# A change to a kernel

A Trainium2 kernel in Tile. Each change is traced through the code before it is run; then its result is given, and at the end why.

## The inputs

From the reference program:

~~~python
D_MODEL = 1024
BATCH = 1
SEQ = 512
DEPTH = 2
DEC_BATCH = 1
DEC_SEQ = 64
PAST_LEN = 256
CHUNK = 64
N_META = 16
RMS_EPS = 1e-6
N_HEADS = 8
HEAD_DIM = 64
ATTN_WIDTH = N_HEADS * HEAD_DIM
ROT_DIM = HEAD_DIM // 4
ROPE_THETA = 500000.0
IDX_HEADS = 4
IDX_DIM = 64
TOPK_MAX = 256
QBLOCK = 128
PAD_CHUNK = 2 ** 30
LRU_WIDTH = 512
LRU_BLOCKS = 8
LRU_BLOCK_DIM = LRU_WIDTH // LRU_BLOCKS
CONV_WIDTH = 4
LRU_C = 8.0
POOL_WIDTH = 512
POOL_WINDOWS = (2, 4, 8, 16)
POOL_GROUPS = 4
POOL_GROUP_DIM = POOL_WIDTH // POOL_GROUPS
POOL_HIST = 15
N_BRANCH = 3
BRANCH_WIDTH = 512
COL_SIZES = (ATTN_WIDTH, ATTN_WIDTH, ATTN_WIDTH, ATTN_WIDTH, IDX_HEADS * IDX_DIM, IDX_DIM, IDX_HEADS,
             LRU_WIDTH, LRU_WIDTH, POOL_WIDTH, POOL_WIDTH, N_BRANCH * D_MODEL)
N_IN = 4 * ATTN_WIDTH + IDX_HEADS * IDX_DIM + IDX_DIM + IDX_HEADS + 2 * LRU_WIDTH + 2 * POOL_WIDTH + N_BRANCH * D_MODEL
kernel_name = 'hybrid_dsa_rglru_pool_stream_step'
~~~

The reference program's inputs, by name, type and shape:

~~~text
x_prompt: float32 [1, 512, 1024]
x_sample: float32 [1, 64, 1024]
cache_k: float32 [2, 1, 256, 8, 64]
cache_v: float32 [2, 1, 256, 8, 64]
cache_kidx: float32 [2, 1, 256, 64]
state_conv: float32 [2, 1, 3, 512]
state_lru: float32 [2, 1, 512]
state_pool: float32 [2, 1, 15, 512]
meta_tokens: float32 [16, 1024]
norm_g: float32 [2, 1024]
w_in: float32 [2, 1024, 7492]
conv_w: float32 [2, 4, 512]
conv_b: float32 [2, 512]
lru_wa: float32 [2, 8, 64, 64]
lru_ba: float32 [2, 512]
lru_wx: float32 [2, 8, 64, 64]
lru_bx: float32 [2, 512]
lru_lambda: float32 [2, 512]
pool_w: float32 [2, 4, 128, 128]
pool_scale: float32 [2, 512]
w_branch_out: float32 [2, 3, 512, 1024]
w_out: float32 [2, 1024, 1024]
final_norm_g: float32 [1024]
~~~

## The kernel

This version passes the check below. Parts that the changes do not touch are left out, as marked.

~~~python
from contextlib import ExitStack
import numpy as np
import concourse.bacc as bacc
import concourse.bass as bass
import concourse.tile as tile
from concourse import mybir
from concourse.bass_utils import run_bass_kernel_spmd
F32 = mybir.dt.float32
F32R = mybir.dt.float32r
BF16 = mybir.dt.bfloat16
AF = mybir.ActivationFunctionType
ALU = mybir.AluOpType
L = 2
D = 1024
NM = 16
SEQ = 512
NP = NM + SEQ
NS = 64
NT = NP + NS
PAST = 256
NH = 8
EPS = 1e-6
MASKED = -3.0e38
TAKEN = -3.3e38
SWAP = [i ^ 8 if i < 16 else i for i in range(32)]
TILES = [(0, 128), (128, 128), (256, 128), (384, 128), (512, 80)]
NPRM = 112
O_CW, O_CB, O_BA, O_BX, O_LAM, O_PS, O_H0, O_CS, O_PH = 0, 16, 20, 24, 28, 32, 36, 40, 52
LOOK_DMA = 6
LOOK_SPLIT = 3
NRAW = 3
NSPL = 3
RATE_LRU = 0.4
RATE_ATT = 0.53
RATE_EARLY = 0.2
def dve(cols, ops):
    return cols / 0.96 + 150 * ops
class Side:
    def __init__(self, rate):
        self.rate = rate
        self.queues = []
        self.credit = 0.0
    def add(self, gen):
        self.queues.append(gen)
    def spend(self, ns):
        self.credit = self.credit + ns * self.rate if self.queues else 0.0
        while self.credit > 0 and self.queues:
            self.step()
    def step(self):
        try:
            self.credit -= next(self.queues[0])
        except StopIteration:
            self.queues.pop(0)
    def drain(self):
        while self.queues:
            self.step()
def build(ctx, tc, ap):
    nc = tc.nc
    pool = lambda name, bufs, **kw: ctx.enter_context(tc.tile_pool(name=name, bufs=bufs, **kw))
    const = pool("const", 1)
    lay = pool("lay", 1)
    xp = pool("xp", 1)
    big = pool("big", 3)
    yp = pool("yp", 1)
    wraw = pool("wraw", NRAW)
    wspl = pool("wspl", NSPL)
    tmp = pool("tmp", 1)
    ep = pool("ep", 3)
    sm = pool("sm", 6)
    lp = pool("lp", 2)
    psa = pool("psa", 3, space=bass.MemoryType.PSUM)
    psq = pool("psq", 2, space=bass.MemoryType.PSUM)
# ... lines 73 to 75 left out
    ident = const.tile([128, 128], F32)
    ones = const.tile([1, 128], F32)
    nc.gpsimd.memset(ones, 1.0)
    rope_c = const.tile([128, NT], F32)
    rope_s = const.tile([128, NT], F32)
    rcnt = const.tile([128, 4, 15], F32)
    prm = const.tile([128, L, NPRM], F32)
    mhalf = const.tile([128, 1], F32)
    nc.gpsimd.memset(mhalf, -0.5)
    vrem = const.tile([128, 4, 4, 128], F32)
    qiz = const.tile([128, 4, 128], F32)
    nc.gpsimd.memset(qiz, 0.0)
    hb = const.tile([128, L, 8], F32)
    psh = const.tile([128, L, 4], F32)
    sp = const.tile([128, 2, L, 4], F32)
    def setup_params():
        nc.vector.tensor_scalar(hb, prm[:, :, O_BA:O_BA + 8], 0.5, None, op0=ALU.mult)
        nc.vector.tensor_scalar(psh, prm[:, :, O_PS:O_PS + 4], 0.5, None, op0=ALU.mult)
        lam = prm[:, :, O_LAM:O_LAM + 4]
        t = [const.tile([128, L, 4], F32, name=f"spt{i}") for i in range(6)]
        nc.vector.scalar_tensor_tensor(t[0], lam, -1.0, lam, op0=ALU.mult, op1=ALU.max)
        nc.scalar.activation(t[1], t[0], AF.Exp, scale=-1.0)
        nc.vector.tensor_scalar(t[2], t[1], 2.0, None, op0=ALU.add)
        nc.vector.reciprocal(t[2], t[2])
        nc.vector.tensor_mul(t[2], t[2], t[1])
        nc.vector.tensor_mul(t[3], t[2], t[2])
        nc.vector.tensor_scalar(t[4], t[3], 1.0 / 17, 1.0 / 15, op0=ALU.mult, op1=ALU.add)
        for n in (13, 11, 9, 7, 5, 3, 1):
            nc.vector.tensor_mul(t[4], t[4], t[3])
            nc.vector.tensor_scalar(t[4], t[4], 1.0 / n, None, op0=ALU.add)
        nc.vector.scalar_tensor_tensor(t[4], t[4], 2.0, t[2], op0=ALU.mult, op1=ALU.mult)
        nc.vector.tensor_scalar(t[5], lam, -1.0, 0.0, op0=ALU.mult, op1=ALU.max)
        nc.vector.tensor_add(t[4], t[4], t[5])
        nc.vector.tensor_scalar(sp[:, 0], t[4], 4.0, None, op0=ALU.mult)
        nc.vector.tensor_scalar(sp[:, 1], t[4], -4.0, None, op0=ALU.mult)
    side = Side(RATE_ATT)
    side_lru = Side(RATE_LRU)
    def spend(ns):
        side_lru.spend(ns)
        side.spend(ns)
    slots = []
    for l in range(L):
        def tchunk(src, ks):
            out = []
            for a, b in ks:
                out.append((src[:, a:b, :], (b - a) * src.shape[2]))
            return out
        s_v = [tchunk(ap["wv"][l], [(0, 4), (4, 8)]), tchunk(ap["wvk"][l], [(0, 3), (3, 6), (6, 8)])]
        s_c = [[(ap["wc"][l, i], 1024)] for i in range(54)]
        s_b = [[[(ap["wb"][l, b, i], 1024)] for i in range(4)] for b in range(3)]
        s_o = [tchunk(ap["wo"][l, i], [(0, 4), (4, 8)]) for i in range(4)]
        slots.append(dict(v=s_v, c=s_c, b=s_b, o=s_o))
    C_QI, C_K, C_Q, C_XB, C_GB, C_XC, C_GC, C_GA, C_GM = 0, 2, 6, 10, 14, 18, 22, 26, 30
# ... lines 129 to 152 left out
    def prefetch(i):
        while done[0] < min(i + LOOK_DMA, len(flat)):
            n = done[0]
            src, size = flat[n]
            r = wraw.tile([128, 1024], F32, name="wr")
# ... lines 158 to 163 left out
        while done[1] < min(i + LOOK_SPLIT, len(flat)):
            n = done[1]
            r, size = w_raw.pop(n), flat[n][1]
            h = wspl.tile([128, 1024], F32R, name="wh")
            lo = wspl.tile([128, 1024], F32R, name="wl")
# ... lines 169 to 172 left out
    def take(ch):
        i = first[id(ch)]
        prefetch(i + len(ch) - 1)
        return [(w_hi.pop(i + n), w_lo.pop(i + n), ch[n][1]) for n in range(len(ch))]
    XTAG = ["lpa", "lpa", "pt", "sc", "rel", "lxc", "lthr", "lthi", "la", "lT"]
    XPOOL = [lp, lp] + [tmp] * 8
    def x_tiles(pre):
        t = []
        for i in range(5):
            t.append([XPOOL[2 * i + h].tile([128, 512], F32, tag=XTAG[2 * i + h], name=f"x{pre}{i}{h}",
                                             **(dict(bufs=4) if i == 0 else {}))
                      for h in range(2)])
        return t
    x1 = dram.tile([NT, D], F32, name="x1")
    gb_t = {}
    def load_g(i):
        g = lay.tile([128, D], F32, name="gB", tag="gb")
        src = ap["gall"]
        nc.sync.dma_start(g, src[i:i + 1, :].broadcast_to([128, D]))
        gb_t[i] = g
    def sumsq(x, rows, ss, col, a, b):
        h = a // 512
        junk = psq.tile([128, 512], F32, name="junk", tag="qk")
        nc.scalar.activation(junk[:rows, :b - a], x[h][:rows, a - 512 * h:b - 512 * h], AF.Square,
                             accum_out=ss[:rows, col:col + 1])
    def rstd_of(ss, n, rows):
        r = sm.tile([128, 2], F32, name="rstd")
        nc.vector.tensor_scalar(r[:rows, 0:1], ss[:rows, 0:1], 1.0 / D, EPS, op0=ALU.mult, op1=ALU.add)
        for i in range(1, n):
            nc.vector.scalar_tensor_tensor(r[:rows, 0:1], ss[:rows, i:i + 1], 1.0 / D, r[:rows, 0:1],
                                           op0=ALU.mult, op1=ALU.add)
        nc.gpsimd.tensor_tensor(r[:rows, 1:2], r[:rows, 0:1], mhalf[:rows], op=ALU.pow)
        return r[:rows, 1:2]
    def norm_T(x, rows, col, rstd, g, xh, xl):
        for h in range(2):
            xs = ep.tile([128, 512], F32, name="xs", tag="e")
            nc.vector.scalar_tensor_tensor(xs[:rows], x[h][:rows], rstd, g[h][:rows], op0=ALU.mult, op1=ALU.mult)
            p = psm.tile([128, 4, 128], F32, name="pT", tag="ms")
            for k in range(4):
                nc.tensor.transpose(p[:, k, :rows], xs[:rows, k * 128:k * 128 + 128], ident[:rows, :rows])
            dh = xh[:, 4 * h:4 * h + 4, col:col + rows]
            nc.scalar.activation(dh, p[:, :, :rows], AF.Copy)
            nc.vector.tensor_sub(xl[:, 4 * h:4 * h + 4, col:col + rows], p[:, :, :rows], dh.bitcast(F32))
    def new_xn():
        return (xp.tile([128, 8, NT], F32R, name="xh"), xp.tile([128, 8, NT], F32R, name="xl"))
    def mm3(out, pairs):
        n = len(pairs)
        for i, (a, b) in enumerate(pairs):
            nc.tensor.matmul(out, lhsT=a, rhs=b, start=(i == 0), stop=(i == n - 1))
    def t_project(ch, cols, src, evac, tiles=TILES):
        w = take(ch)
        sh, sl = src
        for t, (c0, rows) in enumerate(tiles):
            p = psa.tile([128, 512], F32, name="acc", tag="acc")
            pairs, late = [], []
            k = 0
            for hi, lo, size in w:
                for kk in range(size // cols):
                    wh, wl = hi[:, kk * cols:(kk + 1) * cols], lo[:, kk * cols:(kk + 1) * cols]
                    a, b = sh[:, k, c0:c0 + rows], sl[:, k, c0:c0 + rows]
                    pairs += [(a, wh), (b, wh)]
                    late.append((a, wl))
                    k += 1
            mm3(p[:rows, :cols], pairs + late)
            evac(t, c0, rows, p)
            spend(24 * max(cols, 256) / 2.4)
    def c_project(ch, nk, src, pieces, evac, w=None, off=0, stride=128):
        if w is None:
            w = take(ch)
        hi, lo, _ = w[0]
        sh, sl = src
        for i, (c0, n) in enumerate(pieces):
            p = psa.tile([128, 512], F32, name="acc", tag="acc")
            pairs = []
            for k in range(nk):
                wh = hi[:, k * stride + off:k * stride + off + 128]
                wl = lo[:, k * stride + off:k * stride + off + 128]
                a, b = sh[:, k, c0:c0 + n], sl[:, k, c0:c0 + n]
                pairs += [(wh, a), (wh, b), (wl, a)]
            mm3(p[:, :n], pairs)
            evac(i, c0, n, p[:, :n])
            spend(3 * nk * n / 2.4)
    FULL = [(0, 296), (296, 296)]
    def layer(l, xn, x_src, last):
        xh, xl = xn
        s = slots[l]
        C0 = NM if last else 0
        half = (NT - C0) // 2
        PIECES = [(C0, half), (C0 + half, half)]
        NC = NT - C0
        QK_ = big.tile([128, 8 * NT + 256], F32, name="QK", tag="big")
        QK = QK_[:, :8 * NT].rearrange("p (t c) -> p t c", t=8)
        VE = 5 * 512 + 3 * NT
        VI = big.tile([128, VE + 768], F32, name="VI", tag="big")
        V = VI[:, :2560].rearrange("p (t c) -> p t c", t=5)
        QI = VI[:, 2560:VE].rearrange("p (t c) -> p t c", t=3)
        qz = [QK_[:, 8 * NT:].rearrange("p (t c) -> p t c", t=2),
              VI[:, VE:VE + 256].rearrange("p (t c) -> p t c", t=2)]
        qzs = VI[:, VE + 256:].rearrange("p (t c) -> p t c", t=4)
        CH = big.tile([128, 5208], F32, name="CH", tag="big")
        kc = CH[:, 0:1024].rearrange("p (t c) -> p t c", t=4)
        cv = CH[:, 1024:2048].rearrange("p (t c) -> p t c", t=2)
        kx = CH[:, 2048:2304]
        vs = CH[:, 2304:2816]
        XB = CH[:, 2816:2816 + 4 * 598].rearrange("p (g c) -> p g c", g=4)
        prl = prm[:, l]
        bd = lay.tile([128, 2, 4, 128], F32, name="bd", tag="gb")
        pw = lay.tile([128, 4, 128], F32, name="pw")
        def late_loads():
            if l == 0:
                nc.sync.dma_start(rope_s, ap["rope"][1])
                nc.sync.dma_start(rope_c, ap["rope"][0])
                nc.sync.dma_start(prm, ap["prm"])
                nc.sync.dma_start(rcnt, ap["rcnt"])
                setup_params()
                nc.gpsimd.memset(vrem, 0.0)
            nc.sync.dma_start(kx, ap["cxT"][l])
            nc.gpsimd.memset(bd, 0.0)
            nc.sync.dma_start(bd[0:64, :, :, 0:64], ap["lruw"][l, 0:64])
            nc.sync.dma_start(bd[64:128, :, :, 64:128], ap["lruw"][l, 64:128])
            nc.sync.dma_start(kc, ap["ckT"][l])
            nc.sync.dma_start(cv, ap["cv"][l])
            nc.sync.dma_start(pw, ap["poolw"][l])
            nc.gpsimd.memset(qz[0], 0.0)
            nc.gpsimd.memset(VI[:, VE:], 0.0)
            nc.gpsimd.memset(vs[64:128], 0.0)
            nc.gpsimd.memset(XB[:, :, 0:3], 0.0)
            nc.gpsimd.tensor_copy(XB[:, :, 531:534], prl[:, O_CS:O_CS + 12].rearrange("p (g c) -> p g c", g=4))
        wq = lay.tile([128, 5, 4], F32, name="wq")
        wqn = lay.tile([128, 4], F32, name="wqn")
        def rope(x, c0):
            r = x.shape[0]
            t = ep.tile([128, NT], F32, name="rt", tag="e")
            nc.vector.stream_shuffle(t[:r, c0:], x[:, c0:], SWAP)
            nc.gpsimd.tensor_tensor(t[:r, c0:], t[:r, c0:], rope_s[:r, c0:], op=ALU.mult)
            nc.gpsimd.tensor_tensor(x[:, c0:], x[:, c0:], rope_c[:r, c0:], op=ALU.mult)
            nc.vector.tensor_tensor(x[:, c0:], x[:, c0:], t[:r, c0:], op=ALU.add)
        def rotated(ch, dst, pieces):
            def ev(i, c0, n, p):
                nc.scalar.activation(dst[:, c0:c0 + n], p, AF.Copy)
            c_project(ch, 8, xn, pieces, ev)
            rope(dst, pieces[0][0])
        def indexer_keys():
            wt = ep.tile([4, NT], F32, name="wt", tag="e")
            wd = sm.tile([4, 128], F32, name="wd", bufs=1)
            def ev(t, c0, rows, p):
                ev_v(1)(t, c0, rows, p)
                st = sm.tile([128, 68], F32, name="kst", bufs=2)
                nc.scalar.activation(st[:rows], p[:rows, 256:324], AF.Copy)
                q = psm.tile([128, 4, 128], F32, name="pT", tag="ms")
                nc.tensor.transpose(q[:68, 0, :rows], st[:rows], ident[:rows, :rows])
                nc.scalar.activation(QI[0:64, 2, c0:c0 + rows], q[0:64, 0, :rows], AF.Copy)
                nc.scalar.activation(wt[:, c0:c0 + rows], q[64:68, 0, :rows], AF.Copy)
            t_project(s["v"][1], 324, xn, ev)
            rope(QI[0:64, 2], 0)
            nc.vector.tensor_copy(QI[64:128, 2], QI[0:64, 2])
            nc.sync.dma_start(ap["kx"][l], QI[0:64, 2])
            nc.gpsimd.tensor_copy(wd[:, 0:64], wt[:, NP:])
            nc.gpsimd.tensor_copy(wd[:, 64:128], wt[:, NP:])
            p = psm.tile([128, 4, 128], F32, name="pT", tag="ms")
            pw_ = p[:, 0, 0:20].rearrange("p (j h) -> p j h", j=5)
            for j in range(5):
                src = wd if j == 4 else wt[:, NM + 128 * j:NM + 128 * j + 128]
                nc.tensor.transpose(pw_[:, j], src, ident[0:4, 0:4])
            nc.scalar.activation(wq, pw_, AF.Copy)
            nc.scalar.activation(wqn, pw_[:, 0], AF.Copy, scale=-1.0)
        def out_rows(dst_p, dst_s, c0, rows, src):
            n = min(rows, NP - c0)
            nc.sync.dma_start(dst_p[c0:c0 + n], src[:n])
            if n < rows:
                nc.sync.dma_start(dst_s, src[n:rows])
        def ev_v(half_i):
            def f(t, c0, rows, p):
                a = slice(half_i * 256, half_i * 256 + 256)
                nc.scalar.activation(V[:rows, t, a], p[:rows, :256], AF.Copy)
                out_rows(ap["v_p"][l][:, a], ap["v_s"][l][:, a], c0, rows, V[:, t, a])
                if t == 4:
                    nc.sync.dma_start(vs[0:64, a], V[16:80, 4, a])
            return f
        bias = {}
        def kspan(j):
            w = NM + 128 * (j + 1)
            if w <= 512:
                return [(0, w)]
            return [(0, w // 2), (w // 2, w // 2)]
        def index(j):
            sample = j == 4
            rows = 128
            q0 = NP if sample else NM + 128 * j
            w = 320 if sample else NM + 128 * (j + 1)
            sc = tmp.tile([128, 528], F32, name="sc", tag="sc")
# ... lines 364 to 369 left out
            for h in range(4):
                q = qiz[:, h]
                for a, n in spans:
                    p = psq.tile([128, 512], F32, name="pq", tag="qk")
# ... lines 374 to 381 left out
                    else:
                        r = tmp.tile([128, 400], F32, name="rel", tag="rel")
# ... lines 384 to 387 left out
            if j == 0:
                lo = slice(64, 128)
                back = sc[lo, w - 1::-1]
                m8 = sm.tile([128, 8], F32, name="m8", bufs=2)
# ... lines 392 to 395 left out
                b = lp.tile([128, 528], BF16, name="bias", tag="bias")
# ... lines 397 to 401 left out
                return
            if not sample:
                nc.gpsimd.memset(sc[0:64, w - 64:w], MASKED)
            m8 = sm.tile([128, 8], F32, name="m8", bufs=2)
            for _ in range(10 if sample else 16):
                nc.vector.max(m8, sc[:, :w])
                nc.vector.match_replace(sc[:, :w], m8, sc[:, :w], TAKEN)
                yield dve(2 * w, 2) + 90
            b = lp.tile([128, 528], BF16, name="bias", tag="bias")
# ... lines 411 to 413 left out
        def attend(j):
            sample = j == 4
            q0 = NP if sample else NM + 128 * j
            nq = 64 if sample else 128
            w = 320 if sample else NM + 128 * (j + 1)
            wm = w if sample else w - 16
            spans = [(0, 320)] if sample else kspan(j)
            b = bias.pop(j)
            nb = 3 if sample else j + 1
            if sample:
                for o in (0, 64):
                    nc.gpsimd.tensor_copy(qzs[o:o + 64, :, o:o + 64], QK[o:o + 64, 0:4, NP:NT])
            else:
                prem = lp.tile([128, NH, 16], F32, name="prem", tag="prem")
            pvs = {}
            P = {}
            def val(i, u):
                c = slice(u * 128, u * 128 + 128)
                if sample:
                    return cv[:, i, c] if i < 2 else vs[:, c]
                return V[:, i, c]
            def logits(units):
                T, M = {}, {}
                if not sample:
                    i = units[0] // 2
                    for o in (0, 64):
                        nc.gpsimd.tensor_copy(qz[i % 2][o:o + 64, o // 64], QK[o:o + 64, i, q0:q0 + 128])
                for u in units:
                    T[u] = lp.tile([128, 528], F32, name="lpa", tag="lpa", bufs=4)
                    M[u] = sm.tile([128, 4], F32, name="mn")
                for i, (a, n) in enumerate(spans):
                    ps = {}
                    for u in units:
                        p = ps[u] = psq.tile([128, 512], F32, name="pq", tag="qk")
                        if sample:
                            nc.tensor.matmul(p[:, 0:256], lhsT=qzs[:, u], rhs=kc[:, u, :], start=True, stop=True)
                            nc.tensor.matmul(p[:, 256:320], lhsT=qzs[:, u], rhs=QK[:, 4 + u, NP:NT],
                                             start=True, stop=True)
                        else:
                            nc.tensor.matmul(p[:, :n], lhsT=qz[u // 2 % 2][:, u % 2], rhs=QK[:, 4 + u // 2, a:a + n],
                                             start=True, stop=True)
                    for u in units:
                        t, mn = T[u], M[u]
                        nc.vector.tensor_tensor_reduce(t[:, a:a + n], ps[u][:, :n], b[:, a:a + n], -0.125,
                                                       3.0e38 if i == 0 else mn[:, i - 1:i], ALU.add, ALU.min,
                                                       mn[:, i:i + 1])
                i = len(spans) - 1
                for u in units:
                    t, mn = T[u], M[u]
                    nc.scalar.activation(t[:, :w], t[:, :w], AF.Exp, bias=mn[:, i:i + 1], scale=-1.0,
                                         accum_out=mn[:, 2:3])
                    nc.vector.reciprocal(mn[:, 3:4], mn[:, 2:3])
                    nc.gpsimd.tensor_scalar(t[:, :wm], t[:, :wm], mn[:, 3:4], None, op0=ALU.mult)
                    if sample:
                        nc.gpsimd.memset(t[:, w:384], 0.0)
                    else:
                        nc.gpsimd.tensor_scalar(prem[:, u], t[:, wm:w], mn[:, 3:4], None, op0=ALU.mult)
                    P[u] = t
            def values(units):
                i = units[0] if sample else units[0] // 2
                pt = tmp.tile([128, 4, 2, 128], F32, name="pt", tag="pt")
                for n, u in enumerate(units):
                    t = P.pop(u)
                    ps = psm.tile([128, 4, 128], F32, name="pT", tag="ms")
                    for k in range(nb):
                        nc.tensor.transpose(ps[:, k], t[:, 128 * k:128 * k + 128], ident)
                    if u % 2:
                        nc.vector.tensor_copy(pt[:, :nb, n], ps[:, :nb])
                    else:
                        nc.scalar.activation(pt[:, :nb, n], ps[:, :nb], AF.Copy)
                if sample:
                    if i == 0:
                        pvs[0] = psv.tile([128, 4, 128], F32, name="pv", tag="pv")
                    for k in range(nb):
                        nc.tensor.matmul(pvs[0][:, i], lhsT=val(k, i), rhs=pt[:, k, 0], start=(k == 0),
                                         stop=(k == nb - 1))
                    return
                if i % 2 == 0:
                    pvs[i // 2] = psv.tile([128, 2, 2, 128], F32, name="pv", tag="pv")
                for k in range(nb):
                    nc.tensor.matmul(pvs[i // 2][:, i % 2], lhsT=val(k, i), rhs=pt[:, k],
                                     start=(k == 0 and i % 2 == 0), stop=(k == nb - 1), skip_group_check=True)
            def half(a):
                for n in range(2):
                    o = 64 * n
                    nc.scalar.activation(QK[o:o + 64, 2 * a:2 * a + 2, q0:q0 + 128], pvs[a][o:o + 64, :, n], AF.Copy)
            def rest():
                ps = psm.tile([128, 4, 128], F32, name="pT", tag="ms")
                nc.tensor.transpose(ps[:, 0], prem.rearrange("p h c -> p (h c)"), ident)
                pr = tmp.tile([128, 128], F32, name="pr", tag="pr")
                nc.scalar.activation(pr, ps[:, 0], AF.Copy)
                p = psm.tile([128, 4, 128], F32, name="pT", tag="ms")
                for i in range(4):
                    nc.tensor.matmul(p[:, i], lhsT=vrem[:, j, i], rhs=pr, start=True, stop=True)
                a = QK[:, 0:4, q0:q0 + 128]
                nc.vector.tensor_tensor(a, p, a, op=ALU.add)
            groups = [[u] for u in range(4)] if sample else [[2 * u, 2 * u + 1] for u in range(4)]
            for i in range(5):
                if i < 4:
                    logits(groups[i])
                    yield len(groups[i]) * (dve(w, len(spans)) + 160)
                if i > 0:
                    values(groups[i - 1])
                    if not sample and i % 2 == 0:
                        half(i // 2 - 1)
                    yield dve(128 * nb, 1)
            if sample:
                for o in (0, 64):
                    nc.scalar.activation(QK[o:o + 64, 0:4, NP:NT], pvs[0][o:o + 64, :, o:o + 64], AF.Copy)
            else:
                rest()
            yield 300
        def attend_meta():
            n = NM
            mx = sm.tile([128, 3, NH], F32, name="mx", bufs=1)
            lm = sm.tile([128, NH, NM], F32, name="lm", bufs=1)
            bc = lambda a, m: a.rearrange("p (h o) -> p h o", o=1).to_broadcast([n, m, n])
            for s in range(2):
                p = psq.tile([128, 512], F32, name="pq", tag="qk")
                pr = p[:n, :4 * n].rearrange("p (h c) -> p h c", h=4)
                o = 64 * s
                for h in range(4):
                    nc.tensor.matmul(pr[:, h], lhsT=QK[o:o + 64, h, :n], rhs=QK[o:o + 64, 4 + h, :n],
                                     start=True, stop=True)
                nc.vector.tensor_reduce(mx[:n, 0, 4 * s:4 * s + 4], pr, axis=mybir.AxisListType.X, op=ALU.max)
                nc.vector.tensor_tensor(lm[:n, 4 * s:4 * s + 4], pr, bc(mx[:n, 0, 4 * s:4 * s + 4], 4),
                                        op=ALU.subtract)
            yield 1700
            nc.scalar.activation(lm[:n], lm[:n], AF.Exp, scale=0.125)
            nc.vector.tensor_reduce(mx[:n, 1], lm[:n], axis=mybir.AxisListType.X, op=ALU.add)
            nc.vector.reciprocal(mx[:n, 2], mx[:n, 1])
            nc.vector.tensor_tensor(lm[:n], lm[:n], bc(mx[:n, 2], NH), op=ALU.mult)
            yield 1000
            ps = psm.tile([128, 4, 128], F32, name="pT", tag="ms")
            pm = ps[:n, 0, :].rearrange("p (h c) -> p h c", h=NH)
            for h in range(NH):
                nc.tensor.transpose(pm[:, h], lm[:n, h], ident[:n, :n])
            lt = sm.tile([128, NH, NM], F32, name="lt", bufs=1)
            nc.vector.tensor_copy(lt[:n], pm)
            pv = psv.tile([128, 4, 128], F32, name="pv", tag="pv")
            for h in range(NH):
                o = 64 * (h % 2)
                nc.tensor.matmul(pv[o:o + 64, h // 2, :n], lhsT=V[:n, 0, h * 64:h * 64 + 64],
                                 rhs=lt[:n, 4 * (h % 2) + h // 2], start=True, stop=True)
            nc.scalar.activation(QK[:, 0:4, 0:n], pv[:, :, :n], AF.Copy)
            yield 2000
        stl = lay.tile([128, 4, 8], F32, name="stl")
        stp = lay.tile([128, 4, 30], F32, name="stp")
        def ev_pad(dst, pad):
            def f(i, c0, n, p):
                a = min(n, NP - c0)
                nc.scalar.activation(dst[:, pad + c0:pad + c0 + a], p[:, :a], AF.Copy)
                if a < n:
                    o = 2 * pad + c0 + a
                    nc.scalar.activation(dst[:, o:o + n - a], p[:, a:n], AF.Copy)
            return f
        def lru(g):
            xb = XB[:, g]
            n = 595
            xc = tmp.tile([128, 622], F32, name="lxc", tag="lxc")
            cw = lambda j: prl[:, O_CW + 4 * j + g:O_CW + 4 * j + g + 1]
            nc.vector.tensor_scalar(xc[:, :n], xb[:, 0:n], cw(0), prl[:, O_CB + g:O_CB + g + 1],
                                    op0=ALU.mult, op1=ALU.add)
            yield 400
            for j in range(1, 4):
                nc.vector.scalar_tensor_tensor(xc[:, :n], xb[:, j:j + n], cw(j), xc[:, :n],
                                               op0=ALU.mult, op1=ALU.add)
                yield 690
            nc.gpsimd.tensor_copy(stl[:, g, 0:3], xb[:, 528:531])
            nc.gpsimd.tensor_copy(stl[:, g, 4:7], xb[:, 595:598])
            th = []
            for w in range(2):
                t = tmp.tile([128, 622], F32, name=("lthr", "lthi")[w], tag=("lthr", "lthi")[w])
                for a, m in ((0, 298), (298, 297)):
                    p = psm.tile([128, 512], F32, name="pg", tag="ms")
                    nc.tensor.matmul(p[:, :m], lhsT=bd[:, w, g], rhs=xc[:, a:a + m], start=True, stop=True)
                    nc.scalar.activation(t[:, a:a + m], p[:, :m], AF.Tanh, scale=0.5,
                                         bias=hb[:, l, 4 * w + g:4 * w + g + 1])
                th.append(t[:, :n])
                yield 700
            tr, ti = th
            la = tmp.tile([128, 622], F32, name="la", tag="la")[:, :n]
            lT = tmp.tile([128, 622], F32, name="lT", tag="lT")[:, :n]
            s4, n4 = sp[:, 0, l, g:g + 1], sp[:, 1, l, g:g + 1]
            nc.scalar.activation(la, tr, AF.Exp, scale=n4, bias=n4)
            nc.scalar.activation(lT, tr, AF.Tanh, scale=s4, bias=s4)
            nc.scalar.activation(tr, la, AF.Square)
            nc.vector.scalar_tensor_tensor(ti, ti, 1.0, xc[:, :n], op0=ALU.add, op1=ALU.mult)
            nc.vector.scalar_tensor_tensor(lT, tr, 1.0, lT, op0=ALU.add, op1=ALU.mult)
            yield 1400
            nc.scalar.activation(lT, lT, AF.Sqrt)
            nc.vector.scalar_tensor_tensor(lT, lT, 0.5, ti, op0=ALU.mult, op1=ALU.mult)
            yield 700
            nc.vector.tensor_tensor_scan(xb[:, 0:NP], la[:, 0:NP], lT[:, 0:NP], 0.0, ALU.mult, ALU.add)
            nc.vector.tensor_tensor_scan(xb[:, 531:595], la[:, 531:595], lT[:, 531:595],
                                         prl[:, O_H0 + g:O_H0 + g + 1], ALU.mult, ALU.add)
            nc.gpsimd.tensor_copy(stl[:, g, 3:4], xb[:, 527:528])
            nc.gpsimd.tensor_copy(stl[:, g, 7:8], xb[:, 594:595])
            yield 1300
            if g == 3:
                nc.sync.dma_start(ap["st_l"][l], stl)
        def last_values():
            for h in range(NH):
                c = 64 * (h % 2)
                nc.sync.dma_start(vrem[16 * h:16 * h + 16, :, h // 2, c:c + 64], V[0:16, 1:5, h * 64:h * 64 + 64])
        def new_y():
            return (yp.tile([128, 4, NT], F32R, name="yh"), yp.tile([128, 4, NT], F32R, name="yl"))
        def gate(ch):
            e = ep.tile([128, NT], F32, name="e", tag="e")
            def ev(i, c0, n, p):
                nc.scalar.activation(e[:, c0:c0 + n], p, AF.Tanh, scale=0.5)
                nc.vector.scalar_tensor_tensor(e[:, c0:c0 + n], e[:, c0:c0 + n], 1.0, p, op0=ALU.add, op1=ALU.mult)
            c_project(ch, 8, (xh, xl), PIECES, ev)
            return e
        def split_y(y, g, e):
            yh, yl = y
            nc.scalar.activation(yh[:, g, C0:], e[:, C0:], AF.Copy)
            nc.vector.tensor_sub(yl[:, g, C0:], e[:, C0:], yh[:, g, C0:].bitcast(F32))
        state = {}
        def mix(b, n, y):
            if n == 0:
                state["m"] = big.tile([128, 8, NT], F32, name="m", tag="big")
            if n == 2:
                state["mh"] = big.tile([128, 8, NT], F32R, name="mh", tag="big")
                state["ml"] = big.tile([128, 8, NT], F32R, name="ml", tag="big")
            m = state["m"]
            for i in range(4):
                es = []
                for j in (2 * i, 2 * i + 1):
                    e = ep.tile([128, NT], F32, name="e", tag="e")
                    def ev(_, c0, nn, p, e=e):
                        nc.scalar.activation(e[:, c0:c0 + nn], p, AF.Tanh, scale=0.5)
                    c_project(s["c"][C_GM + 8 * b + j], 8, (xh, xl), PIECES, ev)
                    es.append(e)
                w = take(s["b"][b][i])
                for jj in range(2):
                    j, e = 2 * i + jj, es[jj]
                    dst = m[:, j] if n == 0 else e
                    def ev(_, c0, nn, p, e=e, dst=dst):
                        nc.vector.scalar_tensor_tensor(dst[:, c0:c0 + nn], e[:, c0:c0 + nn], 1.0, p,
                                                       op0=ALU.add, op1=ALU.mult)
                    c_project(None, 4, y, PIECES, ev, w=w, off=128 * jj, stride=256)
                    if n == 1:
                        nc.gpsimd.tensor_tensor(m[:, j, C0:], m[:, j, C0:], e[:, C0:], op=ALU.add)
                    if n == 2:
                        nc.gpsimd.tensor_tensor(e[:, C0:], m[:, j, C0:], e[:, C0:], op=ALU.add)
                        mh, ml = state["mh"], state["ml"]
                        nc.scalar.activation(mh[:, j, C0:], e[:, C0:], AF.Copy, scale=0.5)
                        nc.vector.scalar_tensor_tensor(ml[:, j, C0:], e[:, C0:], 0.5, mh[:, j, C0:].bitcast(F32),
                                                       op0=ALU.mult, op1=ALU.subtract)
        def pool_group(g, xq, e, y):
# ... lines 665 to 667 left out
            for i in range(g + 1):
                d = 1 << i
                nxt = tmp.tile([128, 622], F32, name=tags[i % 2], tag=tags[i % 2])
                nc.vector.tensor_add(nxt[:, lo + d:622], cur[:, lo + d:622], cur[:, lo:622 - d])
                cur, lo = nxt, lo + d
            pl = tmp.tile([128, 622], F32, name="lthr", tag="lthr")
            nc.vector.scalar_tensor_tensor(pl[:, w - 1:NP], cur[:, 15 + w - 1:15 + NP], 1.0 / w,
                                           xq[:, 15 + w - 1:15 + NP], op0=ALU.mult, op1=ALU.subtract)
            nc.vector.scalar_tensor_tensor(pl[:, NP:NT], cur[:, 558:622], 1.0 / w, xq[:, 558:622],
                                           op0=ALU.mult, op1=ALU.subtract)
            nc.vector.tensor_mul(pl[:, 0:w - 1], cur[:, 15:15 + w - 1], rcnt[:, g, 0:w - 1])
# ... lines 679 to 681 left out
            for c0, n in PIECES:
                p = psm.tile([128, 512], F32, name="pg", tag="ms")
                nc.tensor.matmul(p[:, :n], lhsT=pw[:, g], rhs=pl[:, c0:c0 + n], start=True, stop=True)
                nc.vector.scalar_tensor_tensor(e[:, c0:c0 + n], p[:, :n], psh[:, l, g:g + 1], e[:, c0:c0 + n],
                                               op0=ALU.mult, op1=ALU.mult)
            split_y(y, g, e)
            if g == 3:
                nc.sync.dma_start(ap["st_p"][l], stp)
        t_project(s["v"][0], 256, xn, ev_v(0))
        late_loads()
        indexer_keys()
        last_values()
        for i in range(2):
            rotated(s["c"][C_QI + i], QI[:, i], FULL)
        side.rate = RATE_EARLY
        side.add(index(4))
        side.add(index(0))
        side.add(index(1))
        for g in range(4):
            c_project(s["c"][C_XB + g], 8, xn, FULL, ev_pad(XB[:, g], 3))
            side_lru.add(lru(g))
        for i in range(4):
            rotated(s["c"][C_K + i], QK[:, 4 + i], FULL)
        nc.sync.dma_start(ap["kT"][l], QK[:, 4:8])
        for i in range(4):
            rotated(s["c"][C_Q + i], QK[:, i], PIECES)
        side_lru.drain()
        side.rate = RATE_ATT
        if not last:
            side.add(attend_meta())
        side.add(attend(4))
        side.add(attend(0))
# ... lines 714 to 719 left out
        for g in range(4):
            e = gate(s["c"][C_GB + g])
            hg = XB[:, g]
            nc.vector.scalar_tensor_tensor(e[:, C0:NP], hg[:, C0:NP], 0.5, e[:, C0:NP], op0=ALU.mult, op1=ALU.mult)
            nc.vector.scalar_tensor_tensor(e[:, NP:NT], hg[:, 531:595], 0.5, e[:, NP:NT], op0=ALU.mult, op1=ALU.mult)
            split_y(y, g, e)
        mix(1, 0, y)
        y = new_y()
        for g in range(4):
            xq = tmp.tile([128, 622], F32, name="lxc", tag="lxc")
            nc.gpsimd.memset(xq[:, 0:15], 0.0)
            nc.gpsimd.tensor_copy(xq[:, 543:558], prl[:, O_PH + 15 * g:O_PH + 15 * g + 15])
            c_project(s["c"][C_XC + g], 8, xn, FULL, ev_pad(xq, 15))
            e = gate(s["c"][C_GC + g])
            pool_group(g, xq, e, y)
        mix(2, 1, y)
        side.drain()
        y = new_y()
        for g in range(4):
            e = gate(s["c"][C_GA + g])
            nc.vector.scalar_tensor_tensor(QK[:, g, C0:], QK[:, g, C0:], 0.5, e[:, C0:], op0=ALU.mult, op1=ALU.mult)
            split_y(y, g, QK[:, g])
        otiles = [(C0 + 128 * i, 128) for i in range(4)] + [(C0 + 512, NT - C0 - 512)]
        x = x_tiles("o")
        for t, (c0, rows) in enumerate(otiles):
            for h in range(2):
                nc.sync.dma_start(x[t][h][:rows], x_src[c0:c0 + rows, h * 512:h * 512 + 512])
        mix(0, 2, y)
        load_g(l + 1)
        g = gb_t[l + 1]
        ss = [sm.tile([128, 3], F32, name=f"ss{t}", bufs=1) for t in range(5)]
        nxt = None if last else new_xn()
        def ev_out(c):
            def f(t, c0, rows, p):
# ... lines 754 to 762 left out
                if c == 3:
                    r = rstd_of(ss[t], 3, rows)
                    if not last:
                        for h in range(2):
                            nc.sync.dma_start(x1[c0:c0 + rows, h * 512:h * 512 + 512], x[t][h][:rows])
                        norm_T(x[t], rows, c0, r, (g[:, 0:512], g[:, 512:1024]), *nxt)
                    else:
                        dst = ap["y_p"][128 * t:128 * t + rows] if t < 4 else ap["y_s"]
                        a, b = x[t][0][:rows], x[t][1][:rows]
                        nc.vector.scalar_tensor_tensor(b, b, r, g[:rows, 512:1024], op0=ALU.mult, op1=ALU.mult)
                        nc.sync.dma_start(dst[:, 512:1024], b)
                        nc.scalar.activation(a, a, AF.Copy, scale=r)
                        nc.sync.dma_start(dst[:, 0:512], a)
            return f
        for c in range(4):
# ... lines 778 to 781 left out
    def load_x(t):
        c0, rows = TILES[t]
        for h in range(2):
            nc.sync.dma_start(x[t][h][:rows], ap["xin"][c0:c0 + rows, h * 512:h * 512 + 512])
    load_x(0)
    g0 = gb_t[0] = lay.tile([128, D], F32, name="gB", tag="gb")
# ... lines 788 to 793 left out
    def warm(n):
        for _ in range(n):
            p = psa.tile([128, 512], F32, name="warm", tag="acc")
            nc.tensor.matmul(p[:, 0:256], lhsT=qiz[:, 0], rhs=qiz[:, 0:2], start=True, stop=True)
    warm(2)
    gp = []
    for h in range(2):
        p = psa.tile([128, 512], F32, name="gp", tag="acc")
# ... lines 802 to 804 left out
    for t, (c0, rows) in enumerate(TILES):
        ss = sm.tile([128, 3], F32, name=f"ss{t}", bufs=1)
# ... lines 807 to 839 left out
    def cols(lo, n, size):
        return w[..., lo:lo + n * size].reshape(L, 128, 8, n, size).transpose(0, 3, 1, 2, 4)
# ... lines 842 to 861 left out
OUTS = dict(y_p=(SEQ, D), y_s=(NS, D), v_p=(L, NP, 512), v_s=(L, NS, 512), kT=(L, 128, 4, NT), kx=(L, 64, NT),
            st_l=(L, 128, 4, 8), st_p=(L, 128, 4, 30))
def kernel(**inputs):
# ... lines 865 to 867 left out
    for k, v in arrays.items():
        ap[k] = nc.dram_tensor(k, v.shape, mybir.dt.from_np(v.dtype), kind="ExternalInput").ap()
    for k, s in OUTS.items():
        ap[k] = nc.dram_tensor(k, s, F32, kind="ExternalOutput").ap()
# ... lines 872 to 880 left out
    st = o["st_p"].transpose(0, 3, 2, 1).reshape(L, 1, 30, 512)
# ... lines 882 to 885 left out
~~~

## The check

Each version is built for the chip and then run in the instruction-level simulator with its race detector on. The run must end, and the outputs must be finite and agree with the reference within bounds. A version can fail by a data race, a semaphore race, a deadlock, NaN or inf, wrong values, a read of memory that it has not written, or a refusal by the build. The simulator fills memory that was never written with NaN and refuses most reads of bytes that still belong to an earlier tile. Tile gives a tile its slot at its first write; tiles of one tag take their slots in the order in which the code first writes them, while other ready work may be reordered; a deadlock over slots is found when the kernel is built.

## Change 1, to the kernel above

~~~diff
--- before.py
+++ after.py
@@ -82,7 +82,6 @@
     prm = const.tile([128, L, NPRM], F32)
     mhalf = const.tile([128, 1], F32)
     nc.gpsimd.memset(mhalf, -0.5)
-    vrem = const.tile([128, 4, 4, 128], F32)
     qiz = const.tile([128, 4, 128], F32)
     nc.gpsimd.memset(qiz, 0.0)
     hb = const.tile([128, L, 8], F32)
@@ -260,20 +259,21 @@
         half = (NT - C0) // 2
         PIECES = [(C0, half), (C0 + half, half)]
         NC = NT - C0
-        QK_ = big.tile([128, 8 * NT + 256], F32, name="QK", tag="big")
-        QK = QK_[:, :8 * NT].rearrange("p (t c) -> p t c", t=8)
+        Q = lay.tile([128, 4, NT], F32, name="Q")
+        KB = big.tile([128, 8 * NT + 4 * (NM + NS)], F32, name="KS", tag="big")
+        KS = KB[:, :8 * NT].bitcast(F32R).rearrange("p (t c) -> p t c", t=8)
+        KR = KB[:, 8 * NT:].rearrange("p (t c) -> p t c", t=4)
         VE = 5 * 512 + 3 * NT
-        VI = big.tile([128, VE + 768], F32, name="VI", tag="big")
+        VI = big.tile([128, VE + 512], F32, name="VI", tag="big")
         V = VI[:, :2560].rearrange("p (t c) -> p t c", t=5)
         QI = VI[:, 2560:VE].rearrange("p (t c) -> p t c", t=3)
-        qz = [QK_[:, 8 * NT:].rearrange("p (t c) -> p t c", t=2),
-              VI[:, VE:VE + 256].rearrange("p (t c) -> p t c", t=2)]
-        qzs = VI[:, VE + 256:].rearrange("p (t c) -> p t c", t=4)
+        qzs = VI[:, VE:].rearrange("p (t c) -> p t c", t=4)
         CH = big.tile([128, 5208], F32, name="CH", tag="big")
         kc = CH[:, 0:1024].rearrange("p (t c) -> p t c", t=4)
         cv = CH[:, 1024:2048].rearrange("p (t c) -> p t c", t=2)
         kx = CH[:, 2048:2304]
         vs = CH[:, 2304:2816]
+        vrem = CH[:, 0:2048].rearrange("p (j i c) -> p j i c", j=4, i=4)
         XB = CH[:, 2816:2816 + 4 * 598].rearrange("p (g c) -> p g c", g=4)
         prl = prm[:, l]
         bd = lay.tile([128, 2, 4, 128], F32, name="bd", tag="gb")
@@ -285,7 +285,6 @@
                 nc.sync.dma_start(prm, ap["prm"])
                 nc.sync.dma_start(rcnt, ap["rcnt"])
                 setup_params()
-                nc.gpsimd.memset(vrem, 0.0)
             nc.sync.dma_start(kx, ap["cxT"][l])
             nc.gpsimd.memset(bd, 0.0)
             nc.sync.dma_start(bd[0:64, :, :, 0:64], ap["lruw"][l, 0:64])
@@ -293,7 +292,6 @@
             nc.sync.dma_start(kc, ap["ckT"][l])
             nc.sync.dma_start(cv, ap["cv"][l])
             nc.sync.dma_start(pw, ap["poolw"][l])
-            nc.gpsimd.memset(qz[0], 0.0)
             nc.gpsimd.memset(VI[:, VE:], 0.0)
             nc.gpsimd.memset(vs[64:128], 0.0)
             nc.gpsimd.memset(XB[:, :, 0:3], 0.0)
@@ -312,12 +310,23 @@
                 nc.scalar.activation(dst[:, c0:c0 + n], p, AF.Copy)
             c_project(ch, 8, xn, pieces, ev)
             rope(dst, pieces[0][0])
+        def keys(i):
+            r = ep.tile([128, NT], F32, name="kr", tag="e")
+            rotated(s["c"][C_K + i], r, FULL)
+            nc.sync.dma_start(ap["kT"][l][:, i], r)
+            nc.gpsimd.tensor_copy(KR[:, i, 0:NM], r[:, 0:NM])
+            nc.gpsimd.tensor_copy(KR[:, i, NM:], r[:, NP:NT])
+            for n in range(2):
+                o, z = 64 * n, 64 - 64 * n
+                hi = KS[o:o + 64, 2 * i + n]
+                nc.scalar.activation(hi, r[o:o + 64], AF.Copy)
+                nc.vector.tensor_sub(KS[z:z + 64, 2 * i + n], r[o:o + 64], hi.bitcast(F32))
         def indexer_keys():
             wt = ep.tile([4, NT], F32, name="wt", tag="e")
             wd = sm.tile([4, 128], F32, name="wd", bufs=1)
             def ev(t, c0, rows, p):
                 ev_v(1)(t, c0, rows, p)
-                st = sm.tile([128, 68], F32, name="kst", bufs=2)
+                st = sm.tile([128, 68], F32, name="kst", bufs=1)
                 nc.scalar.activation(st[:rows], p[:rows, 256:324], AF.Copy)
                 q = psm.tile([128, 4, 128], F32, name="pT", tag="ms")
                 nc.tensor.transpose(q[:68, 0, :rows], st[:rows], ident[:rows, :rows])
@@ -422,10 +431,10 @@
             nb = 3 if sample else j + 1
             if sample:
                 for o in (0, 64):
-                    nc.gpsimd.tensor_copy(qzs[o:o + 64, :, o:o + 64], QK[o:o + 64, 0:4, NP:NT])
+                    nc.gpsimd.tensor_copy(qzs[o:o + 64, :, o:o + 64], Q[o:o + 64, :, NP:NT])
             else:
                 prem = lp.tile([128, NH, 16], F32, name="prem", tag="prem")
-            pvs = {}
+            pvs, qds = {}, {}
             P = {}
             def val(i, u):
                 c = slice(u * 128, u * 128 + 128)
@@ -434,10 +443,16 @@
                 return V[:, i, c]
             def logits(units):
                 T, M = {}, {}
-                if not sample:
-                    i = units[0] // 2
-                    for o in (0, 64):
-                        nc.gpsimd.tensor_copy(qz[i % 2][o:o + 64, o // 64], QK[o:o + 64, i, q0:q0 + 128])
+                if not sample and units[0] % 4 == 0:
+                    qd = qds[0] = tmp.tile([128, 2, 2, 2, 128], F32R, name="qd", tag="qd")
+                    for n in range(2):
+                        o, z = 64 * n, 64 - 64 * n
+                        q = Q[o:o + 64, units[0] // 2:units[0] // 2 + 2, q0:q0 + 128]
+                        hi = qd[o:o + 64, n, 0]
+                        nc.scalar.activation(hi, q, AF.Copy)
+                        nc.vector.tensor_sub(qd[o:o + 64, n, 1], q, hi.bitcast(F32))
+                        nc.scalar.activation(qd[z:z + 64, n, 0], q, AF.Copy)
+                        nc.vector.tensor_sub(qd[z:z + 64, n, 1], q, hi.bitcast(F32))
                 for u in units:
                     T[u] = lp.tile([128, 528], F32, name="lpa", tag="lpa", bufs=4)
                     M[u] = sm.tile([128, 4], F32, name="mn")
@@ -447,11 +462,12 @@
                         p = ps[u] = psq.tile([128, 512], F32, name="pq", tag="qk")
                         if sample:
                             nc.tensor.matmul(p[:, 0:256], lhsT=qzs[:, u], rhs=kc[:, u, :], start=True, stop=True)
-                            nc.tensor.matmul(p[:, 256:320], lhsT=qzs[:, u], rhs=QK[:, 4 + u, NP:NT],
+                            nc.tensor.matmul(p[:, 256:320], lhsT=qzs[:, u], rhs=KR[:, u, NM:],
                                              start=True, stop=True)
                         else:
-                            nc.tensor.matmul(p[:, :n], lhsT=qz[u // 2 % 2][:, u % 2], rhs=QK[:, 4 + u // 2, a:a + n],
-                                             start=True, stop=True)
+                            for k in range(2):
+                                nc.tensor.matmul(p[:, :n], lhsT=qds[0][:, u % 2, k, u // 2 % 2], rhs=KS[:, u, a:a + n],
+                                                 start=(k == 0), stop=(k == 1))
                     for u in units:
                         t, mn = T[u], M[u]
                         nc.vector.tensor_tensor_reduce(t[:, a:a + n], ps[u][:, :n], b[:, a:a + n], -0.125,
@@ -496,16 +512,16 @@
             def half(a):
                 for n in range(2):
                     o = 64 * n
-                    nc.scalar.activation(QK[o:o + 64, 2 * a:2 * a + 2, q0:q0 + 128], pvs[a][o:o + 64, :, n], AF.Copy)
+                    nc.scalar.activation(Q[o:o + 64, 2 * a:2 * a + 2, q0:q0 + 128], pvs[a][o:o + 64, :, n], AF.Copy)
             def rest():
                 ps = psm.tile([128, 4, 128], F32, name="pT", tag="ms")
                 nc.tensor.transpose(ps[:, 0], prem.rearrange("p h c -> p (h c)"), ident)
-                pr = tmp.tile([128, 128], F32, name="pr", tag="pr")
+                pr = tmp.tile([128, 128], F32, name="pr", tag="rel")
                 nc.scalar.activation(pr, ps[:, 0], AF.Copy)
                 p = psm.tile([128, 4, 128], F32, name="pT", tag="ms")
                 for i in range(4):
                     nc.tensor.matmul(p[:, i], lhsT=vrem[:, j, i], rhs=pr, start=True, stop=True)
-                a = QK[:, 0:4, q0:q0 + 128]
+                a = Q[:, :, q0:q0 + 128]
                 nc.vector.tensor_tensor(a, p, a, op=ALU.add)
             groups = [[u] for u in range(4)] if sample else [[2 * u, 2 * u + 1] for u in range(4)]
             for i in range(5):
@@ -519,7 +535,8 @@
                     yield dve(128 * nb, 1)
             if sample:
                 for o in (0, 64):
-                    nc.scalar.activation(QK[o:o + 64, 0:4, NP:NT], pvs[0][o:o + 64, :, o:o + 64], AF.Copy)
+                    nc.scalar.activation(Q[o:o + 64, :, NP:NT], pvs[0][o:o + 64, :, o:o + 64], AF.Copy)
+                last_values()
             else:
                 rest()
             yield 300
@@ -533,7 +550,7 @@
                 pr = p[:n, :4 * n].rearrange("p (h c) -> p h c", h=4)
                 o = 64 * s
                 for h in range(4):
-                    nc.tensor.matmul(pr[:, h], lhsT=QK[o:o + 64, h, :n], rhs=QK[o:o + 64, 4 + h, :n],
+                    nc.tensor.matmul(pr[:, h], lhsT=Q[o:o + 64, h, :n], rhs=KR[o:o + 64, h, :n],
                                      start=True, stop=True)
                 nc.vector.tensor_reduce(mx[:n, 0, 4 * s:4 * s + 4], pr, axis=mybir.AxisListType.X, op=ALU.max)
                 nc.vector.tensor_tensor(lm[:n, 4 * s:4 * s + 4], pr, bc(mx[:n, 0, 4 * s:4 * s + 4], 4),
@@ -555,7 +572,7 @@
                 o = 64 * (h % 2)
                 nc.tensor.matmul(pv[o:o + 64, h // 2, :n], lhsT=V[:n, 0, h * 64:h * 64 + 64],
                                  rhs=lt[:n, 4 * (h % 2) + h // 2], start=True, stop=True)
-            nc.scalar.activation(QK[:, 0:4, 0:n], pv[:, :, :n], AF.Copy)
+            nc.scalar.activation(Q[:, :, 0:n], pv[:, :, :n], AF.Copy)
             yield 2000
         stl = lay.tile([128, 4, 8], F32, name="stl")
         stp = lay.tile([128, 4, 30], F32, name="stp")
@@ -613,6 +630,7 @@
             if g == 3:
                 nc.sync.dma_start(ap["st_l"][l], stl)
         def last_values():
+            nc.gpsimd.memset(vrem, 0.0)
             for h in range(NH):
                 c = 64 * (h % 2)
                 nc.sync.dma_start(vrem[16 * h:16 * h + 16, :, h // 2, c:c + 64], V[0:16, 1:5, h * 64:h * 64 + 64])
@@ -690,7 +708,6 @@
         t_project(s["v"][0], 256, xn, ev_v(0))
         late_loads()
         indexer_keys()
-        last_values()
         for i in range(2):
             rotated(s["c"][C_QI + i], QI[:, i], FULL)
         side.rate = RATE_EARLY
@@ -701,10 +718,9 @@
             c_project(s["c"][C_XB + g], 8, xn, FULL, ev_pad(XB[:, g], 3))
             side_lru.add(lru(g))
         for i in range(4):
-            rotated(s["c"][C_K + i], QK[:, 4 + i], FULL)
-        nc.sync.dma_start(ap["kT"][l], QK[:, 4:8])
+            keys(i)
         for i in range(4):
-            rotated(s["c"][C_Q + i], QK[:, i], PIECES)
+            rotated(s["c"][C_Q + i], Q[:, i], PIECES)
         side_lru.drain()
         side.rate = RATE_ATT
         if not last:
@@ -737,8 +753,8 @@
         y = new_y()
         for g in range(4):
             e = gate(s["c"][C_GA + g])
-            nc.vector.scalar_tensor_tensor(QK[:, g, C0:], QK[:, g, C0:], 0.5, e[:, C0:], op0=ALU.mult, op1=ALU.mult)
-            split_y(y, g, QK[:, g])
+            nc.vector.scalar_tensor_tensor(Q[:, g, C0:], Q[:, g, C0:], 0.5, e[:, C0:], op0=ALU.mult, op1=ALU.mult)
+            split_y(y, g, Q[:, g])
         otiles = [(C0 + 128 * i, 128) for i in range(4)] + [(C0 + 512, NT - C0 - 512)]
         x = x_tiles("o")
         for t, (c0, rows) in enumerate(otiles):
~~~

### Trace

1. The hunks, in order.
 - `vrem` leaves `const` (8192 B per partition).
 - `QK_` splits into `Q` (`lay`, 9472 B), `KS` (F32R view) and `KR`, both inside `KB` (tag "big", 4736 + 320 = 5056 columns). `VI` shrinks to 4848 columns, the `qz` views go, and `vrem` becomes `CH[:, 0:2048]`, over `kc` and `cv`.
 - The `vrem` and `qz[0]` memsets go from `late_loads`.
 - `keys(i)` is new; `kst` drops to one buffer.
 - `attend` uses `Q`, `KR`, the new tile `qd` (tmp, 4096 B), and two accumulating F32R matmuls per span; `pr` moves to tag "rel".
 - `last_values()` moves to the end of `attend(4)` and gains a memset.
 - `attend_meta`, the projections and the final gate switch to `Q`/`KR`.

2. Do the new logits compute the same product? For u = 2i+n, `KS[o:o+64, u]` gets the high part of head n and `KS[z:z+64, u]` its remainder, from `nc.vector.tensor_sub(KS[z:z+64, 2 * i + n], r[o:o + 64], hi.bitcast(F32))`. In `qd`, index k=0 holds the high part of q on both halves, k=1 the remainder on both. So k=0 gives qh·kh + qh·kl and k=1 adds ql·kh + ql·kl. Index `[:, u % 2, k, u // 2 % 2]` fits shape [128, 2, 2, 2, 128]. For u=4 `units[0] % 4 == 0` builds a new `qd` covering heads i=2,3; u=6 reuses it, as u=2 reuses the one built at u=0. The flags `start=(k == 0), stop=(k == 1)` match the Trainium skill's PSUM page: the first matmul of a group clears the bits and the second adds. The values agree.

3. Are the operands legal? Both subtract inputs start at partition o, so the two SBUF inputs share a quadrant; only the output shifts, as `QI[64:128, 2]` from `QI[0:64, 2]` already does. F32R data is written through F32R views by the activation and the subtract. `KR[o:o + 64, h, :n]` and `Q[o:o + 64, h, :n]` start at the same partition. Nothing illegal appears.

4. Is everything written before its first read? `KR[:, i, 0:NM]` and `KR[:, i, NM:]` come from `keys(i)` for i = 0..3, before `side.add(attend_meta())`. `KS` is filled on all 592 columns of all 128 partitions for u = 0..7. `Q` in layer 1 covers only columns from 16 on, and its readers there (q0 ≥ 16, `C0:`) stay in that range. `qzs` is zeroed by `nc.gpsimd.memset(VI[:, VE:], 0.0)`. `vrem` is zeroed and loaded in `last_values`, before `attend(0)` in the FIFO `side`.

5. Does `vrem` overwrite live `kc`/`cv`? Their readers are the `attend(4)` matmuls, recorded before `last_values()` in that generator. The new memset overlaps the same tile `CH`, so the dependency tracking holds it behind those matmuls. The DMAs from `V[0:16, 1:5, ...]` read columns filled long before. No stale read follows from the overlay itself.

6. Space. Additions: Q 9472 + qd 4096 = 13568. Removals: vrem 8192 + pr 512 + one kst buffer 288 after padding = 8992. Net +4576 B. The printed tiles of the earlier version come to about: const 17520, lay 6880, xp 37888, big 3·5208·4 = 62496, yp 18944, wraw 12288, wspl 24576, tmp 21208, ep 7104, sm 2816, lp 11584; total 223304 B. That passing total already exceeds 208 KiB (212992), so the DMA scratch cannot be fully reserved in this build. With the growth it is 227880 B, under 224 KiB = 229376 by 1496 B. Omitted tiles may add to this, so a refusal is possible but not shown.

7. What does the overlay do to the lifetime of `CH`? Tag "big" has three slots: `big = pool("big", 3)`. In a layer `KB`, `VI` and `CH` hold all three. The fourth tile is `state["m"] = big.tile(...)`, first written in `mix(1, 0, y)` by the n == 0 evacuation into `m[:, j]`. Before the change, `CH` had only `XB`, `kc`, `cv`, `kx`, `vs`; the last `XB` use is the `C_GB` gate loop just ahead of that mix, and the sample work comes early in `side`. So `m` took the slot of `CH`. Now `rest()` of each `attend(0..3)` reads `lhsT=vrem[:, j, i]`, which lies in `CH`. The question is whether attend(3) is recorded before `m` is written.

8. Count the pace. The four `C_GB` gates spend 4·2·(3·8·296/2.4 = 2960) = 23680 ns. `mix(1, 0)` spends 8·5920 + 8·2960 = 71040 ns. Even by its end the credit is 94720·0.53 ≈ 50200 ns. Side work: attend_meta 4700, attend(4) about 5070, attend(0) 5110, attend(1) 6700, attend(2) 8300, attend(3) 11100. The selection rounds of index(2) and index(3) add 16·1223 + 16·1490 ≈ 43400. That is at least 84000 ns. The lines adding the later generators are left out; the printed early adds are only index 4, 0, 1, and `side.drain()` stands after `mix(2, 1, y)`. So attend(3) ends well after `m`'s first write in code order. At the first write itself the credit is far smaller still.

9. Can another slot free up for `m`? `KB` is read by the attend(3) logits through `KS`, and `VI` by its value matmuls through `V`. Both outlive the write as well. All three slots therefore have readers still to come.

10. Could reordering run attend(3) first while `m` waits? The evacuations into `m[:, 0]` and `m[:, 1]` hold "acc" accumulators: four pieces against three buffers of `psa`, so every later projection stops. The pool loop's `xq` comes from such projections, hence `pl`, hence `pg` in `psm` tag "ms". Tiles of one tag are first written in code order. By the pool loop's end the credit is about 50200 + 47360·0.53 = 75300 ns, below 84000, so attend(3) still has `pT` tiles of tag "ms" behind those `pg` tiles. They cannot be given slots.

11. The circle: `m` waits for `CH` (or `KB`, `VI`); these wait for attend(3); attend(3)'s "ms" tiles wait behind `pg`; `pg` waits for projections in "acc"; "acc" waits for the evacuation into `m`. Nothing in the printed lines opens it, and layer 0 already meets it.

12. Remaining places. `pr` on "rel" is in the same side stream as `rel`, and `qd` is released after each pair of head groups. `kst` with one buffer only serialises five tiles. None adds a fault.

13. Weighing: arithmetic and ordering hold, and space is narrow but appears to fit. The slot circle over "big" follows from printed lines whichever ready work is reordered, and is expected to be reported when the kernel is built, as a deadlock.

Verdict before the run: it deadlocks (chance of passing: 5 in 100).

### Result

The version deadlocked.

~~~text
DeadlockException: Deadlock detected!
Tile pw_6897 (needed by I-7057, InstDMACopy from kernel.py::294) is waiting for a slot of tag 'pw' (without tag= or offset=, a tile's tag is its name) of pool 'lay' (bufs=1); all of that tag's slots are held by pw_316.
Tile bd_6896 (needed by I-7052, InstMemset from kernel.py::289) is waiting for a slot of tag 'gb' of pool 'lay' (bufs=1); all of that tag's slots are held by gB_6160.
Tile lxc_3385 (needed by I-3386, InstMemset from kernel.py::746) is waiting for a slot of tag 'lxc' (without tag= or offset=, a tile's tag is its name) of pool 'tmp' (bufs=1); all of that tag's slots are held by lxc_3205.
Tile wh_2382 (needed by I-2384, InstActivation from kernel.py::168) is waiting for a slot of tag 'wh' (without tag= or offset=, a tile's tag is its name) of pool 'wspl' (bufs=3); all of that tag's slots are held by wh_2147, wh_2212, wh_2278.
Tile m_2143 (needed by I-2295, InstTensorScalarPtr from kernel.py::671) is waiting for a slot of tag 'big' of pool 'big' (bufs=3); all of that tag's slots are held by CH_314, KS_312, VI_313.
Tile wr_2380 (needed by I-2381, InstDMACopy from kernel.py::160) is waiting for a slot of tag 'wr' (without tag= or offset=, a tile's tag is its name) of pool 'wraw' (bufs=3); all of that tag's slots are held by wr_2145, wr_2210, wr_2276.
Tile acc_2344 (needed by I-2345, InstMatmult from kernel.py::220) is waiting for a slot of tag 'acc' (without tag= or offset=, a tile's tag is its name) of pool 'psa' (bufs=3); all of that tag's slots are held by acc_2282, acc_2312, acc_2326.
Tile qd_4343 (needed by I-4344, InstActivation from kernel.py::452) is waiting for a slot of tag 'qd' (without tag= or offset=, a tile's tag is its name) of pool 'tmp' (bufs=1); all of that tag's slots are held by qd_3479.
Tile pq_3559 (needed by I-3560, InstMatmult from kernel.py::469) is waiting for a slot of tag 'qk' of pool 'psq' (bufs=2); all of that tag's slots are held by pq_3492, pq_3495.
[cut]
~~~

## Trying a fix

Steps 7 to 11 found it: `m_2143`, needed by I-2295, waits while `CH_314`, `KS_312` and `VI_313` hold all three `big` slots. `vrem` in `CH` set it off. A repair must end `CH` with `attend(4)`; `qzs`, idle afterwards in `VI`, fits one block's 512 columns.

~~~diff
--- before.py
+++ after.py
@@ -274,5 +274,5 @@
         kx = CH[:, 2048:2304]
         vs = CH[:, 2304:2816]
-        vrem = CH[:, 0:2048].rearrange("p (j i c) -> p j i c", j=4, i=4)
+        vrem = qzs
         XB = CH[:, 2816:2816 + 4 * 598].rearrange("p (g c) -> p g c", g=4)
         prl = prm[:, l]
@@ -434,4 +434,5 @@
                     nc.gpsimd.tensor_copy(qzs[o:o + 64, :, o:o + 64], Q[o:o + 64, :, NP:NT])
             else:
+                last_values(j)
                 prem = lp.tile([128, NH, 16], F32, name="prem", tag="prem")
             pvs, qds = {}, {}
@@ -521,5 +522,5 @@
                 p = psm.tile([128, 4, 128], F32, name="pT", tag="ms")
                 for i in range(4):
-                    nc.tensor.matmul(p[:, i], lhsT=vrem[:, j, i], rhs=pr, start=True, stop=True)
+                    nc.tensor.matmul(p[:, i], lhsT=vrem[:, i], rhs=pr, start=True, stop=True)
                 a = Q[:, :, q0:q0 + 128]
                 nc.vector.tensor_tensor(a, p, a, op=ALU.add)
@@ -537,5 +538,5 @@
                 for o in (0, 64):
                     nc.scalar.activation(Q[o:o + 64, :, NP:NT], pvs[0][o:o + 64, :, o:o + 64], AF.Copy)
-                last_values()
+                nc.gpsimd.memset(vrem, 0.0)
             else:
                 rest()
@@ -630,9 +631,8 @@
             if g == 3:
                 nc.sync.dma_start(ap["st_l"][l], stl)
-        def last_values():
-            nc.gpsimd.memset(vrem, 0.0)
+        def last_values(j):
             for h in range(NH):
                 c = 64 * (h % 2)
-                nc.sync.dma_start(vrem[16 * h:16 * h + 16, :, h // 2, c:c + 64], V[0:16, 1:5, h * 64:h * 64 + 64])
+                nc.sync.dma_start(vrem[16 * h:16 * h + 16, h // 2, c:c + 64], V[0:16, j + 1, h * 64:h * 64 + 64])
         def new_y():
             return (yp.tile([128, 4, NT], F32R, name="yh"), yp.tile([128, 4, NT], F32R, name="yl"))
~~~

No later block reads `CH`, so `m` can take its slot as in the passing version. The memset follows the last `qzs` matmul; each block's eight transfers overwrite the same diagonal blocks after the previous `rest()`, so the zeros stay. `VI` was already live through `attend(3)`, and no space is added. The narrow total from step 6 and faults hidden behind the deadlock remain as risks, but passing is the likelier outcome. Chance of passing: 77 in 100.

The patched version was refused by the build.

~~~text
DOES NOT COMPILE: [INTERNAL_ERROR] [NCC_INLA001] Unhandled exception with message: === BIR verification failed ===
Reason: Instruction output is consumed by FP32r matmult I-2622 but is not rounded to FP32r
Instruction: I-1225
Opcode: TensorCopy
Instruction Source: (TensorCopy: I-1225)Source Kernel "kernel:"File "kernel.py",line 317
Output index: 0
Argument AP:
Access Pattern: [[5056,128],[1,16]]
Offset: 4736
Memory Location: {KS_312}@SB<0,85568>(128x20224)#Internal DebugInfo: <KS_312||[128, 5056]>
[cut]
~~~

### A second try, on top of the first

The run shows the first fault gone: the deadlock is no longer reported, and a refusal that it hid shows. I-1225, the `TensorCopy` into `KR[:, i, 0:NM]` at line 317, writes 16 columns at offset 4736 of `KS_312`, exactly 8·592, just past `KS`. I-2622, an FP32r matmul, reads that location and demands rounded writers. Evidently the verifier judges the whole tile: the printed logits read only the first 4736 columns. Change 1 set this off by carving F32 `KR` from `KB`, beside the F32R view. The second `KR` copy has the same slip; the cut message names only I-1225. A repair can give F32 keys another tile. `VI` has room: 4848 + 320 = 5168 columns, below `CH`'s 5208, and F32 uses in its printed matmuls.

~~~diff
--- before.py
+++ after.py
@@ -261,12 +261,11 @@
         NC = NT - C0
         Q = lay.tile([128, 4, NT], F32, name="Q")
-        KB = big.tile([128, 8 * NT + 4 * (NM + NS)], F32, name="KS", tag="big")
-        KS = KB[:, :8 * NT].bitcast(F32R).rearrange("p (t c) -> p t c", t=8)
-        KR = KB[:, 8 * NT:].rearrange("p (t c) -> p t c", t=4)
+        KS = big.tile([128, 8, NT], F32R, name="KS", tag="big")
         VE = 5 * 512 + 3 * NT
-        VI = big.tile([128, VE + 512], F32, name="VI", tag="big")
+        VI = big.tile([128, VE + 512 + 4 * (NM + NS)], F32, name="VI", tag="big")
         V = VI[:, :2560].rearrange("p (t c) -> p t c", t=5)
         QI = VI[:, 2560:VE].rearrange("p (t c) -> p t c", t=3)
-        qzs = VI[:, VE:].rearrange("p (t c) -> p t c", t=4)
+        qzs = VI[:, VE:VE + 512].rearrange("p (t c) -> p t c", t=4)
+        KR = VI[:, VE + 512:].rearrange("p (t c) -> p t c", t=4)
         CH = big.tile([128, 5208], F32, name="CH", tag="big")
         kc = CH[:, 0:1024].rearrange("p (t c) -> p t c", t=4)
~~~

`KS` now has only F32R writers, as `mh` and `xh` do, and `qd` is F32R throughout. `KR` sits in an F32 tile, zeroed early and filled by `keys` before its readers. The `big` slots stay at `CH`'s size, and `VI` already outlives every reader of `KR`. The simulator has yet to judge values and races, and another build refusal may have been hidden, but passing is likely. Chance of passing: 80 in 100.

The patched version passed the check.

The run confirms that the deadlock is gone and, in the simulator, that `vrem` in `qzs` and `KR` in `VI` give right values without a race; the patched version was not run on a chip. The patch cures the slot circle and ends the mixed FP32r location. It gives up the `CH` overlay and loading all remainders at once: from the second block on, each block's transfers wait for the previous `rest()`. That no later `index` reads `CH` through `kx` rests on left-out lines and on the run. The first try's "must" is too strict: it is enough that no use of `CH` waits on work behind `m`'s first write, and `CH` still holds `XB` for the `C_GB` loop.

## Why change 1 failed

Tiles of one tag are first written in code order, as the check's text says, and a slot is freed only after the last use of its tile. Before the change the last uses of `CH` were in `attend(4)` and the `C_GB` loop. By the printed pace `attend(4)` may end after `m`'s first write in code order, but neither use waits on work behind that write. The second rule comes from the build's message: each output that an FP32r matmul is held to consume must be rounded to FP32r. Previously keys and logits were F32.

On a chip. The build stops while the instructions are being ordered, so no program exists and nothing reaches a chip.

The trace in hindsight. The forecast of a deadlock was right, though step 13 says a little too much with "follows from printed lines". Steps 7 to 10 decide it: readers still to come make `m` wait, and step 10 gives why they cannot run first.

Step 3 ends with "Nothing illegal appears", and the first try's run contradicts that: the plain F32 copies into `KR` shared the location of `KS`, which the build refused. The deadlock had hidden this.

Step 8 rests partly on left-out lines, since the adds of `index(2)`, `index(3)` and the later `attend` calls are not printed. Step 10's link over tag "ms" is printed in the code, but no "ms" line is shown in the message.

The space doubt of step 6 is settled for the patched version: it keeps `Q` and `qd`, leaves the size of the "big" slots unchanged, and was built.

To carry over. When a buffer is folded into a pooled tile that another tile must succeed, find the last use of the whole tile in code order. Compare it with the first write of the next tile of that tag, and follow whether that use itself waits on work behind that write. Where an FP32r matmul reads the shared tile, check also that what is written into it is rounded to FP32r; here the build held a copy into the columns past `KS` to that rule.
